# A change to a kernel

A Trainium2 kernel in Tile. Each change is traced through the code before it is run; then its result is given, and at the end why.

## The inputs

From the reference program:

~~~python
D_MODEL = 1024
BATCH = 1
SEQ = 256
DEPTH = 2
GRID_W = 64
CTX_LEN = 256
EPS = 1e-6
N_MOD = 6
F_GROUPS = 4
F_GROUP_DIM = 64
F_WIDTH = F_GROUPS * F_GROUP_DIM
NA_HEADS = 8
NA_HEAD_DIM = 64
NA_WIDTH = NA_HEADS * NA_HEAD_DIM
WIN_H = 8
WIN_W = 16
Q_BLOCK = 16
KEY_SPAN = Q_BLOCK + WIN_W
CONV_GROUPS = 4
CONV_GROUP_DIM = 64
CONV_WIDTH = CONV_GROUPS * CONV_GROUP_DIM
CONV_K = 3
N_BRANCH = 3
Q_OFF = F_WIDTH
K_OFF = Q_OFF + NA_WIDTH
V_OFF = K_OFF + NA_WIDTH
U_OFF = V_OFF + NA_WIDTH
B_OFF = U_OFF + CONV_WIDTH
C_OFF = B_OFF + CONV_WIDTH
G_OFF = C_OFF + CONV_WIDTH
PROJ_WIDTH = G_OFF + N_BRANCH * D_MODEL
SPLITS = (Q_OFF, K_OFF, V_OFF, U_OFF, B_OFF, C_OFF, G_OFF)
D_FF = 2816
N_EXPERTS = 8
TOP_K = 2
D_FF_EXPERT = 3584
N_DENSE = (DEPTH + 1) // 2
N_MOE = DEPTH // 2
kernel_name = "hybrid_fnet_natten_shortconv_moe_dit"
_drawn_inputs = setup_inputs
def setup_inputs(seed: int = 0) -> dict:
    key = jax.random.key(seed)
    ks = jax.random.split(key, 24)
    f32 = jnp.float32
    D = D_MODEL
    def nrm(k, shape, scale):
        return jax.random.normal(k, shape, f32) * scale
    return {
        "x": nrm(ks[0], (BATCH, SEQ, D), 1.0),
        "c": nrm(ks[1], (BATCH, D), 1.0),
        "ctx": nrm(ks[2], (BATCH, CTX_LEN, D), 1.0),
        "c_ctx": nrm(ks[3], (D,), 1.0),
        "norm1_g": 1.0 + nrm(ks[4], (DEPTH, D), 0.1),
        "norm2_g": 1.0 + nrm(ks[5], (DEPTH, D), 0.1),
        "w_ada": nrm(ks[6], (DEPTH, D, N_MOD * D), 0.5 * D ** -0.5),
        "b_ada": nrm(ks[7], (DEPTH, N_MOD * D), 0.01),
        "w_in": nrm(ks[8], (DEPTH, D, PROJ_WIDTH), D ** -0.5),
        "conv_w": nrm(ks[9], (DEPTH, CONV_K, CONV_WIDTH), CONV_K ** -0.5),
        "na_rpb": nrm(ks[10], (DEPTH, NA_HEADS, 2 * WIN_H - 1, 2 * WIN_W - 1), 0.1),
        "w_fourier": nrm(ks[11], (DEPTH, F_WIDTH, D), F_WIDTH ** -0.5),
        "w_na": nrm(ks[12], (DEPTH, NA_WIDTH, D), NA_WIDTH ** -0.5),
        "w_conv_out": nrm(ks[13], (DEPTH, CONV_WIDTH, D), CONV_WIDTH ** -0.5),
        "w_out": nrm(ks[14], (DEPTH, D, D), D ** -0.5),
        "ffn_w_gate": nrm(ks[15], (N_DENSE, D, D_FF), D ** -0.5),
        "ffn_w_up": nrm(ks[16], (N_DENSE, D, D_FF), D ** -0.5),
        "ffn_w_down": nrm(ks[17], (N_DENSE, D_FF, D), D_FF ** -0.5),
        "moe_router": nrm(ks[18], (N_MOE, D, N_EXPERTS), D ** -0.5),
        "moe_w_gate": nrm(ks[19], (N_MOE, N_EXPERTS, D, D_FF_EXPERT), D ** -0.5),
        "moe_w_up": nrm(ks[20], (N_MOE, N_EXPERTS, D, D_FF_EXPERT), D ** -0.5),
        "moe_w_down": nrm(ks[21], (N_MOE, N_EXPERTS, D_FF_EXPERT, D), D_FF_EXPERT ** -0.5),
        "final_g": 1.0 + nrm(ks[22], (D,), 0.1),
    }
def setup_inputs(seed=0):
    import zlib
    import numpy as np
    out = dict(_drawn_inputs(seed))
    spreads = {}
    factors = {}
    for name, (base, spread) in spreads.items():
        noise = np.random.default_rng([zlib.crc32(name.encode()), seed]).standard_normal(out[name].shape)
        drawn = base * np.exp(spread * noise) if base else spread * noise
        out[name] = jnp.asarray(drawn.astype(out[name].dtype))
    for name, factor in factors.items():
        out[name] = (out[name] * factor).astype(out[name].dtype)
    return out
~~~

## The kernel

This version passes the check below.

~~~python
from contextlib import ExitStack
import numpy as np
import concourse.bass as bass
import concourse.tile as tile
from concourse import mybir
F32 = mybir.dt.float32
F32R = mybir.dt.float32r
I32 = mybir.dt.int32
U32 = mybir.dt.uint32
AF = mybir.ActivationFunctionType
ALU = mybir.AluOpType
AX = mybir.AxisListType
P = 128
D = 1024
KD = 8
S = 256
T = 512
L = 2
GW = 64
EPS = 1e-6
FF = 22
FF_GROUPS = ((0, 8), (8, 8), (16, 6))
NE = 8
FE = 7
NEG = -1e30
RING = 6
MORE = 2
EARLY = (("cc", (KD, 2)), ("sel2", (2,)), ("g1", (L, KD)), ("bada", (L, 48)), ("ident", (P,)))
LATER = (("g2", (L, KD)), ("gf", (KD,)), ("convw", (L, 2, 3)), ("tri", (P,)), ("iot", (P,)),
         ("router", (KD, 32)), ("sel8", (NE,)))
FOURIER = (("cd", (S,)), ("cl", (2, S)), ("nsl", (2, S)))
class Stream:
    def __init__(self, net, plan, ahead, parts):
        self.net, self.plan, self.ahead, self.parts = net, plan, ahead, parts
        self.loaded, self.raws = 0, {}
        self.units = [(i, j) for i, (_, _, nu, _, _) in enumerate(plan) for j in range(nu)]
        self.at, self.made, self.ready = 0, 0, {}
    def load(self, upto):
        nc = self.net.nc
        while self.loaded < min(upto, len(self.plan)):
            _, src, _, n, pool = self.plan[self.loaded]
            t = pool.tile([P, 2048], F32, tag="raw", name="raw")
            nc.sync.dma_start(t[:, :n], src)
            self.raws[self.loaded] = t
            self.loaded += 1
    def make(self, upto):
        net = self.net
        while self.made < min(upto, len(self.units)):
            i, j = self.units[self.made]
            self.load(i + self.ahead)
            key, _, nu, n, _ = self.plan[i]
            raw = self.raws[i]
            if key[0] in ("a0", "ada", "at"):
                self.ready[self.made] = raw
            else:
                m = n // nu
                wh, wl = self.parts[self.made % len(self.parts)]
                h = wh.tile([P, 1024], F32R, tag="wh", name="wh")
                lo = wl.tile([P, 1024], F32R, tag="wl", name="wl")
                net.split(h[:, :m], lo[:, :m], raw[:, j * m:(j + 1) * m])
                self.ready[self.made] = (h, lo)
            if j == nu - 1:
                del self.raws[i]
            self.made += 1
    def next(self, *key):
        i, _ = self.units[self.at]
        assert self.plan[i][0] == key, (self.plan[i][0], key)
        self.make(self.at + len(self.parts))
        u = self.ready.pop(self.at)
        self.at += 1
        return u
class Net:
    def __init__(self, nc, tc, es, a):
        self.nc, self.tc, self.a = nc, tc, a
        pool = lambda name, bufs=1, **kw: es.enter_context(tc.tile_pool(name=name, bufs=bufs, **kw))
        self.cst = pool("cst")
        self.wraw = pool("wraw", 3)
        self.wh = pool("wh", 4)
        self.wl = pool("wl", 4)
        self.ps = pool("ps", 8, space=bass.MemoryType.PSUM)
        self.tmp = pool("tmp", 2)
    def bank(self):
        return self.ps.tile([P, 512], F32, tag="ps", name="ps")
    def t2(self):
        return self.tmp.tile([P, T], F32, tag="t2", name="t2", bufs=5)
    def split(self, h, lo, src):
        self.nc.scalar.copy(h, src)
        self.nc.vector.tensor_sub(lo, src, h.bitcast(F32))
    def mm3(self, ps, wh, wl, xh, xl, start, stop):
        nc = self.nc
        nc.tensor.matmul(ps, wh, xh, start=start, stop=False)
        nc.tensor.matmul(ps, wh, xl, start=False, stop=False)
        nc.tensor.matmul(ps, wl, xh, start=False, stop=stop)
    def unit_mm(self, todo, x, n0, n1, k0=0, nk=KD, ks=None):
        xh, xl = x
        for k in range(nk) if ks is None else ks:
            c = slice((k0 + k) * P, (k0 + k + 1) * P)
            for ps, (h, lo) in todo:
                self.mm3(ps[:, n0:n1], h[:, c], lo[:, c], xh(k)[:, n0:n1], xl(k)[:, n0:n1], k == 0, k == nk - 1)
def pairs(pool, n, name, dt, w=T, bufs=None):
    ts = [pool.tile([P, 2, w], dt, tag=f"w{w}", name=f"{name}{i}", bufs=bufs) for i in range((n + 1) // 2)]
    return lambda k: ts[k // 2][:, k % 2]
def side0():
    return [(("ada", 0, b), b, k) for b in (1, 2) for k in range(KD)]
def side1():
    return [(2 * i, 2 if i < 8 else 1) for i in range(24)]
def make_plan(a, net):
    plan = []
    add = lambda key, src, nu=2, n=2048: plan.append((key, src, nu, n, net.wraw))
    def mixing(l, side):
        w = a["w_in"][l]
        if l == 0:
            add(("a0", 0), a["w_a0"][0], 1)
            add(("v", l), w[0])
            add(("a0", 1), a["w_a0"][1], 1)
            add(("qk", l), w[2])
            add(("a0", 2), a["w_a0"][2], 1)
            add(("a0", 3), a["w_a0"][3], 1)
            add(("v", l), w[1])
            for k in range(4, KD):
                add(("a0", k), a["w_a0"][k], 1)
            add(("qk", l), w[3])
        else:
            for n, i in (("qk", 2), ("qk", 3), ("v", 0), ("v", 1)):
                add((n, l), w[i])
        for n, i in (("f", 6), ("qk", 4), ("u", 7), ("qk", 5), ("c", 9), ("b", 8)):
            add((n, l), w[i])
        for m in range(KD):
            add(("gb", l), a["w_gb"][l, 2 * m])
            add(("gb", l), a["w_gb"][l, 2 * m + 1])
            for key, b, k in side[2 * m:2 * m + 2]:
                add(key, a["w_ada"][k * P:(k + 1) * P, (b - 1) * 2048:b * 2048], 1)
        for g in range(4):
            add(("out", l), a["w_out"][l, g])
    mixing(0, side0())
    side = side1()
    for f0, nf in FF_GROUPS:
        for f in range(f0, f0 + nf):
            add(("gu",), a["w_gu"][f])
            for m, _ in side[f:f + 1]:
                add(("at", m), a["w_at"][m // 2], 1)
        for g in range(4):
            n = 2 * nf * P
            add(("dn",), a["w_dn"][g, :, f0 * P * 2:f0 * P * 2 + n], 2, n)
            if f0 + nf == FF:
                for m, _ in side[FF + g:FF + g + 1]:
                    add(("at", m), a["w_at"][m // 2], 1)
    mixing(1, [])
    return plan
def expert_plan(a, pools):
    plan, n = [], 0
    steps = [(e, f) for e in range(NE) for f in range(FE)]
    for i in range(len(steps) + 1):
        srcs = []
        if i < len(steps):
            e, f = steps[i]
            srcs += [(("g", e, f), a["moe_g"][e, f, hf]) for hf in range(2)]
            srcs += [(("u", e, f), a["moe_u"][e, f, hf]) for hf in range(2)]
        if i > 0:
            e, f = steps[i - 1]
            srcs += [(("d", e, f), a["moe_d"][e, f, hf]) for hf in range(2)]
        for key, src in srcs:
            plan.append((key, src, 2, 2048, pools[n % len(pools)]))
            n += 1
    return plan
def build(nc, tc, a, out):
    with ExitStack() as es:
        net = Net(nc, tc, es, a)
        cst, tmp = net.cst, net.tmp
        st = Stream(net, make_plan(a, net), 3, [(net.wh, net.wl)] * 4)
        def packed(name, parts, pool, eng):
            sizes = [int(np.prod(sh)) for _, sh in parts]
            t = pool.tile([P, sum(sizes)], F32, name=name)
            eng.dma_start(t, a[name])
            views, o = [], 0
            for (_, sh), n in zip(parts, sizes):
                v = t[:, o:o + n]
                if len(sh) == 2:
                    v = v.rearrange("p (a b) -> p a b", a=sh[0])
                if len(sh) == 3:
                    v = v.rearrange("p (a b c) -> p a b c", a=sh[0], b=sh[1])
                views.append(v)
                o += n
            return views
        cc, sel2, g1, bada, ident = packed("early", EARLY, cst, nc.scalar)
        res = cst.tile([P, KD, T], F32, name="res")
        for k in range(0, KD, 2):
            nc.sync.dma_start(res[:, k:k + 2], a["xT"][:, k:k + 2])
        ones = cst.tile([P, P], F32, name="ones")
        nc.vector.memset(ones, 1.0)
        eps = cst.tile([P, 1], F32, name="eps")
        nc.vector.memset(eps, EPS)
        cs = cst.tile([P, KD, 32], F32, name="cs")
        nc.vector.memset(cs, 0.0)
        nc.scalar.activation(cs[:, :, 0:2], cc, AF.Silu)
        mods = [cst.tile([P, 48, 2], F32, name=f"mod{l}") for l in range(L)]
        sc0 = cst.tile([P, KD, 2], F32, name="sc0")
        banks = {}
        def mod_first(k):
            w = st.next("a0", k)
            pm = net.bank()
            for kk in range(KD):
                q = kk % 4
                nc.tensor.matmul(pm[32 * q:32 * q + 32, :S], cs[:, kk, :], w[:, kk * S:(kk + 1) * S],
                                 start=kk < 4, stop=kk >= 4)
            row = net.t2()
            nc.vector.tensor_copy(row[:, :S], pm[:, :S])
            return pm, row
        def mod_first_end(k, pm, row):
            pt = pm[:, S:S + 4].rearrange("p (a b) -> p a b", a=2)
            for j in range(2):
                nc.tensor.matmul(pt[:, j], row[:, j * P:(j + 1) * P], sel2, start=True, stop=True)
            nc.vector.tensor_tensor(mods[0][:, k:k + KD + 1:KD], pt,
                                    bada[:, 0, k:k + KD + 1:KD, None].to_broadcast([P, 2, 2]), op=ALU.add)
            nc.vector.scalar_tensor_tensor(sc0[:, k], mods[0][:, KD + k], 1.0,
                                           g1[:, 0, k:k + 1].to_broadcast([P, 2]), op0=ALU.add, op1=ALU.mult)
        def mod_rows(l, b, k):
            if k == 0:
                banks[l, b] = net.bank()
            pm = banks[l, b]
            w = st.next("ada", l, b)
            for q in range(4):
                nc.tensor.matmul(pm[32 * q:32 * q + 32, :], cs[:, k, :], w[:, q * 512:(q + 1) * 512],
                                 start=k == 0, stop=k == KD - 1)
            if k < KD - 1:
                return
            row = net.t2()
            nc.vector.tensor_copy(row, pm)
            pt = net.bank()
            for j in range(4):
                nc.tensor.transpose(pt[:, j * P:(j + 1) * P], row[:, j * P:(j + 1) * P], ident)
            src = pt.rearrange("p (j q s) -> p j q s", j=4, q=4)
            for q in range(4):
                o = slice(b * 16 + q * 4, b * 16 + q * 4 + 4)
                nc.vector.tensor_tensor(mods[l][:, o, :], src[:, :, q, 0:2],
                                        bada[:, l, o, None].to_broadcast([P, 4, 2]), op=ALU.add)
        def mod_blocks(l, m, ns, csb, junk):
            w = st.next("at", m)
            for j in range(2):
                for s in range(ns):
                    nc.vector.tensor_tensor_reduce(junk, w[:, j * D:(j + 1) * D], csb[:, s], 1.0,
                                                   bada[:, l, m + j:m + j + 1], ALU.mult, ALU.add,
                                                   mods[l][:, m + j, s:s + 1])
        def scales(l, which, g, ns=2):
            t = cst.tile([P, KD, 2], F32, name=f"sc{l}{which}")
            nc.vector.scalar_tensor_tensor(
                t[:, :, :ns], mods[l][:, (3 * which + 1) * KD:(3 * which + 2) * KD, :ns], 1.0,
                g[:, l, :, None].to_broadcast([P, KD, ns]), op0=ALU.add, op1=ALU.mult)
            return t
        acc = cst.tile([P, T], F32, name="acc")
        LAT, CTX, ALL = (0, S), (S, T), (0, T)
        lastsq = {}
        def square(k, cols):
            c = slice(*cols)
            if k == 0:
                nc.scalar.activation(acc[:, c], res[:, 0, c], AF.Square)
                return
            sq = net.t2()
            nc.scalar.activation(sq[:, c], res[:, k, c], AF.Square)
            if k < KD - 1:
                nc.vector.tensor_add(acc[:, c], acc[:, c], sq[:, c])
            else:
                lastsq[cols] = sq
        def rms(parts):
            pm = net.bank()
            for t in range(2):
                for i, x in enumerate(parts):
                    nc.tensor.matmul(pm[:, t:t + 1], x[:, t * P:(t + 1) * P], ones[:, 0:1],
                                     start=i == 0, stop=i == len(parts) - 1)
            rt = tmp.tile([P, 2], F32, tag="rt", name="rt", bufs=2)
            nc.scalar.activation(rt, pm[:, 0:2], AF.Sqrt, bias=eps, scale=1.0 / D)
            nc.vector.reciprocal(rt, rt)
            return rt
        def spread(rt):
            d = tmp.tile([P, 2, P], F32, tag="dg", name="dg", bufs=1)
            for t in range(2):
                nc.vector.tensor_scalar(d[:, t], ident, rt[:, t:t + 1], None, op0=ALU.mult)
            pm = net.bank()
            nc.tensor.matmul(pm[:, :S], ones, d.rearrange("p a b -> p (a b)"), start=True, stop=True)
            return pm[:, :S]
        R = {}
        def rstd(cols):
            c = slice(*cols)
            R[cols[0]] = spread(rms([acc[:, c], lastsq[cols][:, c]]))
        def norm_chunk(l, which, sc, hx, k, cols):
            s, c = cols[0] // S, slice(*cols)
            hh, hl = hx[0](k)[:, c], hx[1](k)[:, c]
            t = net.t2()
            sh = mods[l][:, 3 * which * KD + k, s:s + 1]
            nc.vector.scalar_tensor_tensor(t[:, c], res[:, k, c], sc[:, k, s:s + 1], R[cols[0]],
                                           op0=ALU.mult, op1=ALU.mult)
            nc.scalar.activation(hh, t[:, c], AF.Identity, bias=sh)
            nc.vector.scalar_tensor_tensor(hl, t[:, c], sh, hh.bitcast(F32), op0=ALU.add, op1=ALU.subtract)
        def gated_add(l, which, m, pm, cols):
            for s in range(cols[0] // S, cols[1] // S):
                c = slice(s * S, s * S + S)
                nc.vector.scalar_tensor_tensor(
                    res[:, m, c], pm[:, c], mods[l][:, (3 * which + 2) * KD + m, s:s + 1], res[:, m, c],
                    op0=ALU.mult, op1=ALU.add)
        def project_out(l, which, unit, x, nk, m, cols, last):
            pm = net.bank()
            net.unit_mm([(pm, unit)], x, cols[0], cols[1], 0, nk)
            gated_add(l, which, m, pm, cols)
            if last:
                square(m, cols)
        def into_norm(l, which, key, x, nk, m0, start):
            us = [st.next(*key) for _ in range(2)]
            for j in range(2):
                project_out(l, which, us[j], x, nk, m0 + j, LAT, True)
            project_out(l, which, us[0], x, nk, m0, CTX, True)
            rstd(LAT)
            project_out(l, which, us[1], x, nk, m0 + 1, CTX, True)
        later = []
        def mixing(act, den, own, l, wide, beside=None):
            last = l == L - 1
            nq = S if last else T
            streams = (0,) if last else (0, 1)
            qpad = [den.tile([P, 2, nq], F32, name=f"qpad{i}") for i in range(2)]
            for t in qpad:
                nc.vector.memset(t[64:, 0], 0.0)
                nc.vector.memset(t[:64, 1], 0.0)
            hx = pairs(act, KD, "hh", F32R, T, wide), pairs(act, KD, "hl", F32R, T, wide)
            v = pairs(act, 4, "v", F32, T, wide)
            def project(unit, n):
                pm = net.bank()
                net.unit_mm([(pm, unit)], hx, 0, n)
                return pm
            def values(pv, unit, kk, i):
                (h, lo), k, c = unit, 2 * kk + i, slice(i * 512, i * 512 + 512)
                for t in range(4):
                    ts = slice(t * P, t * P + P)
                    net.mm3(pv[t], hx[0](k)[:, ts], hx[1](k)[:, ts], h[:, c], lo[:, c], k == 0, k == KD - 1)
            kts = {}
            def queries(c, pm):
                q = qpad[c % 2]
                nc.scalar.mul(q[:64, 0, :nq], pm[:64, :nq], 0.125)
                nc.scalar.mul(q[64:, 1, :nq], pm[64:, :nq], 0.125)
            def keys(c, pm):
                kts[c] = den.tile([P, T], F32, tag="kt", name="kt", bufs=2)
                nc.scalar.copy(kts[c], pm)
            def job_q(c):
                queries(c, project(st.next("qk", l), nq))
            def job_k(c):
                keys(c, project(st.next("qk", l), T))
            zf, zu, cx = (act.tile([P, 2, nq], F32, tag=f"w{nq}", name=n) for n in ("zf", "zu", "cx"))
            yfh, yfl = pairs(act, 2, "yfh", F32R, nq), pairs(act, 2, "yfl", F32R, nq)
            ych, ycl = pairs(act, 2, "ych", F32R, nq), pairs(act, 2, "ycl", F32R, nq)
            def job_f(c):
                nc.scalar.copy(zf[:, c, :nq], project(st.next("f", l), nq)[:, :nq])
            def job_u(c):
                nc.scalar.copy(zu[:, c, :nq], project(st.next("u", l), nq)[:, :nq])
            def job_c(c):
                pm = project(st.next("c", l), nq)
                u, x, w = zu[:, c], cx[:, c], later[2][:, l, c]
                nc.vector.tensor_mul(u[:, :nq], u[:, :nq], pm[:, :nq])
                nc.scalar.mul(x[:, :nq], u[:, :nq], w[:, 1:2])
                for s in streams:
                    b = s * S
                    nc.vector.scalar_tensor_tensor(x[:, b + 1:b + S], u[:, b:b + S - 1], w[:, 0:1],
                                                   x[:, b + 1:b + S], op0=ALU.mult, op1=ALU.add)
                    nc.vector.scalar_tensor_tensor(x[:, b:b + S - 1], u[:, b + 1:b + S], w[:, 2:3],
                                                   x[:, b:b + S - 1], op0=ALU.mult, op1=ALU.add)
            def job_b(c):
                pm = project(st.next("b", l), nq)
                x = cx[:, c, :nq]
                nc.vector.tensor_mul(x, x, pm[:, :nq])
                net.split(ych(c)[:, :nq], ycl(c)[:, :nq], x)
            gates = []
            def job_gate():
                pm = project(st.next("gb", l), nq)
                g = den.tile([P, nq], F32, tag="g", name="g", bufs=3)
                nc.scalar.activation(g, pm[:, :nq], AF.Sigmoid)
                gates.append(g)
            abs_ = {}
            four = []
            def fourier_a(s):
                cd = four[0]
                ab = abs_[s] = act.tile([P, 2, 512], F32, tag="w512", name="ab", bufs=wide)
                for t in range(2):
                    pm = net.bank()
                    for c in range(2):
                        nc.tensor.matmul(pm[:, c * S:(c + 1) * S], zf[:, c, s * S + t * P:s * S + t * P + P],
                                         cd, start=True, stop=True)
                    nc.scalar.copy(ab[:, t], pm)
            def fourier_b(s):
                ab, (_, cl, nsl) = abs_[s], four
                pm = net.bank()
                for c in range(2):
                    for t in range(2):
                        nc.tensor.matmul(pm[:, c * S:(c + 1) * S], ab[:, t, c * S:c * S + P], cl[:, t],
                                         start=t == 0, stop=False)
                        nc.tensor.matmul(pm[:, c * S:(c + 1) * S], ab[:, t, c * S + P:c * S + 2 * P], nsl[:, t],
                                         start=False, stop=t == 1)
                for c in range(2):
                    net.split(yfh(c)[:, s * S:s * S + S], yfl(c)[:, s * S:s * S + S], pm[:, c * S:(c + 1) * S])
            ah, al = pairs(act, 4, "ah", F32R, nq), pairs(act, 4, "al", F32R, nq)
            prob, pts = {}, {}
            def scores(c, s, j):
                nk = T if s == 0 else S
                k0 = T - nk
                if s == 0:
                    bias = den.tile([P, 2, S], F32, tag="bias", name="bias", bufs=2)
                    nc.gpsimd.dma_start(bias, a["bias"][l, 2 * c + j])
                banks = [net.bank() for _ in range(2)]
                for qt in range(2):
                    nc.tensor.matmul(banks[qt][:, :nk], qpad[c % 2][:, j, s * S + qt * P:s * S + qt * P + P],
                                     kts[c][:, k0:T], start=True, stop=True)
                ps = []
                for qt in range(2):
                    b = banks[qt]
                    if s == 0:
                        nc.vector.tensor_add(b[:, :S], b[:, :S], bias[:, qt])
                    m = tmp.tile([P, 4], F32, tag="sm", name="sm", bufs=6)
                    nc.vector.tensor_reduce(m[:, 0:1], b[:, :nk], axis=AX.X, op=ALU.max, negate=True)
                    p = net.t2()
                    nc.scalar.activation(p[:, :nk], b[:, :nk], AF.Exp, bias=m[:, 0:1], accum_out=m[:, 1:2])
                    nc.vector.reciprocal(m[:, 2:3], m[:, 1:2])
                    nc.vector.tensor_scalar(p[:, :nk], p[:, :nk], m[:, 2:3], None, op0=ALU.mult)
                    ps.append(p)
                prob[c, s, j] = ps
            def turned(c, s, j):
                n = (T if s == 0 else S) // P
                pt = pts[c, s, j] = act.tile([P, 4, S], F32, tag="w512", name="pt", bufs=wide)
                for qt in range(2):
                    p = prob[c, s, j][qt]
                    tr = net.bank()
                    for i in range(n):
                        nc.tensor.transpose(tr[:, i * P:(i + 1) * P], p[:, i * P:(i + 1) * P], ident)
                    cp = nc.scalar.copy if qt == 0 else nc.vector.tensor_copy
                    cp(pt[:, :n, qt * P:(qt + 1) * P], tr[:, :n * P].rearrange("p (a b) -> p a b", b=P))
            def weighted(c, s):
                nk = T if s == 0 else S
                k0 = (T - nk) // P
                po = net.bank()
                for i in range(nk // P):
                    for j in range(2):
                        nc.tensor.matmul(po[64 * j:64 * j + 64, :S],
                                         v(k0 + i)[:, (2 * c + j) * 64:(2 * c + j) * 64 + 64],
                                         pts[c, s, j][:, i, :], start=i == 0, stop=i == nk // P - 1)
                net.split(ah(c)[:, s * S:s * S + S], al(c)[:, s * S:s * S + S], po[:, :S])
            if l == 0:
                keep = act.tile([P, 2, T], F32, tag="w512", name="keep", bufs=wide)
                rts = [rms([acc[:, c0:c0 + S], lastsq[ALL][:, c0:c0 + S]]) for c0 in (0, S)]
                x = mod_first(0)
                for rt, c0 in zip(rts, (0, S)):
                    R[c0] = keep[:, 0, c0:c0 + S]
                    nc.vector.tensor_copy(R[c0], spread(rt))
                pv = [net.bank() for _ in range(4)]
                pq, pk = net.bank(), net.bank()
                vu, qk = {}, []
                def first(k):
                    values(pv, vu[k // 2], k // 2, k % 2)
                    net.unit_mm([(pq, qk[0]), (pk, qk[1])], hx, 0, T, ks=(k,))
                for k in range(KD):
                    if k:
                        x = mod_first(k)
                    if k == 0:
                        vu.update({0: st.next("v", l), 1: st.next("v", l)})
                    if k == 3:
                        vu.update({2: st.next("v", l), 3: st.next("v", l)})
                    if k == 1:
                        qk += [st.next("qk", l), st.next("qk", l)]
                    if k > 1:
                        first(k - 2)
                    mod_first_end(k, *x)
                    for cols in (LAT, CTX):
                        norm_chunk(l, 0, sc0, hx, k, cols)
                first(KD - 2)
                first(KD - 1)
                queries(0, pq)
                keys(0, pk)
                c0 = 1
            else:
                qk = [st.next("qk", l) for _ in range(4)]
                pb = [net.bank() for _ in range(4)]
                todo = list(zip(pb, qk))
                sc = scales(l, 0, g1)
                for k in range(KD):
                    norm_chunk(l, 0, sc, hx, k, LAT)
                    net.unit_mm(todo, hx, 0, S, ks=(k,))
                    if k == 3:
                        rstd(CTX)
                for k in range(KD):
                    norm_chunk(l, 0, sc, hx, k, CTX)
                    net.unit_mm(todo[1::2], hx, S, T, ks=(k,))
                for c in range(2):
                    queries(c, pb[2 * c])
                    keys(c, pb[2 * c + 1])
                pv = [net.bank() for _ in range(4)]
                for kk in range(4):
                    u = st.next("v", l)
                    for i in range(2):
                        values(pv, u, kk, i)
                c0 = 2
            for t in range(4):
                nc.scalar.copy(v(t), pv[t])
            if l == 0:
                later.extend(packed("later", LATER, cst, nc.sync))
            four.extend(packed("fourier", FOURIER, den, nc.sync))
            jobs = []
            if l == 0:
                jobs += [(job_q, 1), (job_k, 1)]
            jobs += [(job_f, 0), (job_f, 1), (job_q, 2), (job_k, 2), (job_u, 0), (job_u, 1), (job_q, 3), (job_k, 3),
                     (job_c, 0), (job_c, 1), (job_b, 0), (job_b, 1), (job_gate,), (job_gate,)]
            t = 2 * (2 - c0) + 1
            after = {t + 1: (fourier_a, 0), t + 2: (fourier_b, 0)}
            if not last:
                after.update({t + 3: (fourier_a, 1), t + 4: (fourier_b, 1)})
            groups = [(c, s, j) for c in range(4) for s in streams for j in range(2)]
            per = -(-len(jobs) // len(groups))
            done = 0
            def run(n):
                nonlocal done
                for f, *args in jobs[done:done + n]:
                    f(*args)
                    if done in after:
                        g, s = after[done]
                        g(s)
                    done += 1
            prev = None
            for g in groups:
                if prev:
                    turned(*prev)
                scores(*g)
                run(per)
                if prev and prev[2] == 1:
                    weighted(prev[0], prev[1])
                prev = g
            turned(*prev)
            job_gate()
            weighted(prev[0], prev[1])
            mh, ml = pairs(own, KD, "mh", F32R, nq), pairs(own, KD, "ml", F32R, nq)
            branches = (((yfh, yfl), 0, 2), ((ah, al), 2, 4), ((ych, ycl), 6, 2))
            side = side0() if l == 0 else []
            for m in range(KD):
                if m:
                    for _ in range(3):
                        job_gate()
                br = st.next("gb", l)
                for i in (0, 2, 1):
                    x, k0, nk = branches[i]
                    pm = net.bank()
                    net.unit_mm([(pm, br)], x, 0, nq, k0, nk)
                    nc.vector.tensor_mul(gates[i], gates[i], pm[:, :nq])
                g = gates[0]
                nc.vector.tensor_add(g, g, gates[2])
                nc.vector.tensor_add(g, g, gates[1])
                net.split(mh(m), ml(m), g)
                gates.clear()
                for (_, l_, b), _, k in side[2 * m:2 * m + 2]:
                    mod_rows(l_, b, k)
                if beside:
                    beside(m)
            return mh, ml
        def mixed(l, x, between=None):
            if l == 0:
                for m in range(KD - 2):
                    project_out(l, 0, st.next("out", l), x, KD, m, ALL, True)
                into_norm(l, 0, ("out", l), x, KD, KD - 2, None)
            else:
                for m in range(KD):
                    project_out(l, 0, st.next("out", l), x, KD, m, LAT, True)
                    between(m)
        def ffn(act, csb, junk, l):
            side = side1()
            sc = scales(l, 1, later[0])
            hx = pairs(act, KD, "hh", F32R), pairs(act, KD, "hl", F32R)
            for f0, nf in FF_GROUPS:
                ih, il = pairs(act, nf, "ih", F32R), pairs(act, nf, "il", F32R)
                for f in range(f0, f0 + nf):
                    pg, pu = net.bank(), net.bank()
                    ug, uu = st.next("gu"), st.next("gu")
                    if f == 0:
                        for i, cols in enumerate((LAT, CTX)):
                            for k in range(KD):
                                norm_chunk(l, 1, sc, hx, k, cols)
                                net.unit_mm([(pg, ug), (pu, uu)], hx, *cols, ks=(k,))
                                if cols == LAT and k == 3:
                                    rstd(CTX)
                    else:
                        net.unit_mm([(pg, ug)], hx, 0, T)
                        net.unit_mm([(pu, uu)], hx, 0, T)
                    sg = net.t2()
                    nc.scalar.activation(sg, pg, AF.Silu)
                    nc.vector.tensor_mul(sg, sg, pu)
                    net.split(ih(f - f0), il(f - f0), sg)
                    for m, ns in side[f:f + 1]:
                        mod_blocks(1, m, ns, csb, junk)
                end = f0 + nf == FF
                for m in range(KD - 2 if end else KD):
                    project_out(l, 1, st.next("dn"), (ih, il), nf, m, ALL, end)
                    if end and m % 2:
                        for b, ns in side[FF + m // 2:FF + m // 2 + 1]:
                            mod_blocks(1, b, ns, csb, junk)
                if end:
                    into_norm(l, 1, ("dn",), (ih, il), nf, KD - 2, None)
        for k in range(KD):
            square(k, ALL)
        with tc.tile_pool(name="den", bufs=1) as den, tc.tile_pool(name="act", bufs=22) as act:
            mixed(0, mixing(act, den, act, 0, 22))
        g2, gf, convw, tri, iot, router, sel8 = later
        late = lambda **kw: tc.tile_pool(reuse_waits="tile", **kw)
        with late(name="adm", bufs=1) as adm, late(name="ffn", bufs=24) as act:
            csb = adm.tile([P, 2, D], F32, name="csb")
            nc.gpsimd.dma_start(csb, a["cb"])
            nc.scalar.activation(csb, csb, AF.Silu)
            junk = adm.tile([P, D], mybir.dt.bfloat16, name="junk")
            ffn(act, csb, junk, 0)
        route_pool = es.enter_context(late(name="route", bufs=1, side="right"))
        route = Route(net, route_pool, res, mods[1], router, ident, ones, eps)
        with late(name="own", bufs=8, side="right") as own:
            with late(name="den1", bufs=1) as den, late(name="act1", bufs=9) as act:
                x = mixing(act, den, own, 1, 14, route.shifts)
            more = lambda **kw: es.enter_context(late(**kw))
            ring, hi2, lo2 = more(name="ring", bufs=RING), more(name="hi2", bufs=MORE), more(name="lo2", bufs=MORE)
            pre = more(name="pre", bufs=1)
            route.start(pre, scales(1, 1, g2, 1))
            mixed(1, x, route.chunk)
        mo = es.enter_context(late(name="mo", bufs=1))
        pools = [net.wraw] * 3 + [ring] * RING
        parts = [(net.wh, net.wl)] * 4 + [(hi2, lo2)] * MORE
        stream = lambda: Stream(net, expert_plan(a, pools), len(pools), parts)
        most, run = experts(net, pre, mo, res, mods[1], route, rms([acc[:, :S], lastsq[LAT]]),
                            ident, ones, tri, iot, sel8)
        def finish():
            sums = [net.bank() for _ in range(2)]
            for k in range(KD):
                sq = mo.tile([P, S], F32, tag="sq", name="sq", bufs=3)
                nc.scalar.activation(sq, res[:, k, :S], AF.Square)
                for t in range(2):
                    nc.tensor.matmul(sums[t][:, 0:1], sq[:, t * P:(t + 1) * P], ones[:, 0:1],
                                     start=k == 0, stop=k == KD - 1)
            rt = mo.tile([P, 2], F32, tag="frt", name="frt")
            for t in range(2):
                nc.scalar.activation(rt[:, t:t + 1], sums[t][:, 0:1], AF.Sqrt, bias=eps, scale=1.0 / D)
            nc.vector.reciprocal(rt, rt)
            rb = spread(rt)
            o = pre.tile([P, KD, S], F32, tag="y", name="o")
            for k in range(0, KD, 2):
                for j in range(2):
                    nc.vector.scalar_tensor_tensor(o[:, k + j], res[:, k + j, :S], gf[:, k + j:k + j + 1], rb,
                                                   op0=ALU.mult, op1=ALU.mult)
                nc.sync.dma_start(out[:, k:k + 2], o[:, k:k + 2])
        run(stream(), 0)
        finish()
        reg = nc.values_load(most[0:1, 0:1], min_val=0, max_val=S)
        with tc.If(reg > P):
            run(stream(), P)
            finish()
class Route:
    def __init__(self, net, pool, res, mods, router, ident, ones, eps):
        self.net, self.pool, self.res, self.mods, self.router = net, pool, res, mods, router
        self.ident, self.ones, self.eps = ident, ones, eps
        self.shift = pool.tile([P, D], F32, name="shift")
        self.bias = pool.tile([P, NE], F32, name="bias")
    def shifts(self, k):
        net, nc = self.net, self.net.nc
        if k == 0:
            self.pb = net.bank()
        if k % 4 == 0:
            self.ps = net.bank()
        t = self.pool.tile([P, P], F32, tag="shb", name="shb", bufs=1)
        nc.vector.tensor_scalar(t, self.ones, self.mods[:, 3 * KD + k, 0:1], None, op0=ALU.mult)
        nc.tensor.matmul(self.pb[:, :NE], t, self.router[:, k, :NE], start=k == 0, stop=k == KD - 1)
        nc.tensor.matmul(self.ps[:, k % 4 * P:(k % 4 + 1) * P], t, self.ident, start=True, stop=True)
        if k % 4 == 3:
            nc.scalar.copy(self.shift[:, (k - 3) * P:(k + 1) * P], self.ps)
        if k == KD - 1:
            nc.vector.tensor_copy(self.bias, self.pb[:, :NE])
    def start(self, pre, sc):
        self.sc = sc
        self.x = pre.tile([P, KD, S], F32, tag="y", name="x")
    def chunk(self, k):
        net, nc = self.net, self.net.nc
        if k == 0:
            self.part = net.bank()
            self.rows = [[net.bank() for _ in range(2)] for _ in range(2)]
        nc.vector.tensor_scalar(self.x[:, k], self.res[:, k, :S], self.sc[:, k, 0:1], None, op0=ALU.mult)
        q = k % 4
        if q == 3:
            for j in range(4):
                nc.tensor.matmul(self.part[32 * j:32 * j + 32, :S], self.router[:, k - 3 + j], self.x[:, k - 3 + j],
                                 start=k < 4, stop=k >= 4)
        for t in range(2):
            nc.tensor.transpose(self.rows[t][k // 4][:, q * P:(q + 1) * P], self.x[:, k, t * P:(t + 1) * P],
                                self.ident)
        if k == KD - 3:
            d = self.pool.tile([P, 1], F32, name="sqrt")
            nc.scalar.activation(d, self.eps, AF.Sqrt)
def experts(net, pre, mo, res, mods, route, rt, ident, ones, tri, iot, sel8):
    nc = net.nc
    part = mo.tile([P, S], F32, name="part")
    nc.vector.tensor_copy(part, route.part[:, :S])
    pl = net.bank()
    for t in range(2):
        nc.tensor.matmul(pl[:, t * NE:(t + 1) * NE], part[:, t * P:(t + 1) * P], sel8, start=True, stop=True)
    lg = mo.tile([P, 2, NE], F32, name="lg")
    for t in range(2):
        nc.vector.scalar_tensor_tensor(lg[:, t], pl[:, t * NE:(t + 1) * NE], rt[:, t:t + 1], route.bias,
                                       op0=ALU.mult, op1=ALU.add)
    top = mo.tile([P, 2, 8], F32, name="top")
    idx = mo.tile([P, 2, 8], U32, name="idx")
    idf = mo.tile([P, 2, 8], F32, name="idf")
    m1 = mo.tile([P, 2, NE], F32, name="m1")
    sel = mo.tile([P, 2, NE], F32, name="sel")
    for t in range(2):
        nc.vector.max(out=top[:, t], in_=lg[:, t])
    for t in range(2):
        nc.vector.max_index(out=idx[:, t], in_max=top[:, t], in_values=lg[:, t])
    nc.vector.tensor_copy(idf, idx)
    for t in range(2):
        nc.vector.tensor_scalar(m1[:, t], iot[:, :NE], idf[:, t, 0:1], None, op0=ALU.is_equal)
    for t in range(2):
        nc.vector.scalar_tensor_tensor(sel[:, t], iot[:, :NE], idf[:, t, 1:2], m1[:, t],
                                       op0=ALU.is_equal, op1=ALU.add)
    pp = net.bank()
    nc.tensor.matmul(pp[:, 0:NE], tri, sel[:, 0], start=True, stop=True)
    nc.tensor.matmul(pp[:, NE:2 * NE], ones, sel[:, 0], start=True, stop=False)
    nc.tensor.matmul(pp[:, NE:2 * NE], tri, sel[:, 1], start=False, stop=True)
    pos = mo.tile([P, 2, NE], F32, name="pos")
    nc.vector.tensor_copy(pos, pp[:, :2 * NE].rearrange("p (a b) -> p a b", a=2))
    rows = pre.tile([P, 2, D], F32, name="rows")
    for q in range(2):
        for t in range(2):
            x = rows[:, t, q * 512:(q + 1) * 512]
            nc.scalar.activation(x, route.rows[t][q], AF.Copy, scale=rt[:, t:t + 1])
            nc.gpsimd.tensor_tensor(x, x, route.shift[:, q * 512:(q + 1) * 512], op=ALU.add)
    def rest():
        w = mo.tile([P, 4, 2], F32, name="tw")
        nc.vector.tensor_sub(w[:, 0], top[:, :, 1], top[:, :, 0])
        nc.scalar.activation(w[:, 1], w[:, 0], AF.Exp)
        nc.vector.tensor_scalar(w[:, 2], w[:, 1], 1.0, None, op0=ALU.add)
        nc.vector.reciprocal(w[:, 2], w[:, 2])
        nc.vector.tensor_mul(w[:, 3], w[:, 1], w[:, 2])
        for t in range(2):
            nc.vector.tensor_sub(gate[:, t], sel[:, t], m1[:, t])
            nc.vector.tensor_scalar(gate[:, t], gate[:, t], w[:, 3, t:t + 1], None, op0=ALU.mult)
            nc.vector.scalar_tensor_tensor(gate[:, t], m1[:, t], w[:, 2, t:t + 1], gate[:, t],
                                           op0=ALU.mult, op1=ALU.add)
        pc = net.bank()
        for t in range(2):
            nc.tensor.matmul(pc[:, :NE], ones, sel[:, t], start=t == 0, stop=t == 1)
        m = mo.tile([P, 1], F32, name="m")
        nc.vector.tensor_reduce(m, pc[:, :NE], axis=AX.X, op=ALU.max)
        nc.vector.tensor_copy(most, m)
    gate = mo.tile([P, 2, NE], F32, name="gate")
    most = mo.tile([P, 1], I32, name="most")
    def prepare(e, base):
        of = mo.tile([P, 2, P], F32, tag="of", name="of", bufs=2)
        for t in range(2):
            if base:
                pb = mo.tile([P, 1], F32, tag="pb", name="pb", bufs=4)
                nc.vector.tensor_scalar(pb, pos[:, t, e:e + 1], -float(base), None, op0=ALU.add)
            else:
                pb = pos[:, t, e:e + 1]
            nc.vector.tensor_scalar(of[:, t], iot, pb, sel[:, t, e:e + 1], op0=ALU.is_equal, op1=ALU.mult)
        xh = mo.tile([P, KD, P], F32R, tag="xh", name="xh", bufs=2)
        xl = mo.tile([P, KD, P], F32R, tag="xl", name="xl", bufs=2)
        for q in range(2):
            pm = net.bank()
            for j in range(4):
                c = slice((4 * q + j) * P, (4 * q + j + 1) * P)
                for t in range(2):
                    nc.tensor.matmul(pm[:, j * P:(j + 1) * P], rows[:, t, c], of[:, t], start=t == 0, stop=t == 1)
            net.split(xh[:, 4 * q:4 * q + 4].rearrange("p a b -> p (a b)"),
                      xl[:, 4 * q:4 * q + 4].rearrange("p a b -> p (a b)"), pm)
        return xh, xl, of
    def prepare_end(e, of):
        pm = net.bank()
        for t in range(2):
            nc.tensor.transpose(pm[:, t * P:(t + 1) * P], of[:, t], ident)
        for t in range(2):
            nc.tensor.matmul(pm[:, 2 * P:2 * P + 1], of[:, t], gate[:, t, e:e + 1], start=t == 0, stop=t == 1)
        oht = mo.tile([P, S], F32R, tag="oht", name="oht", bufs=2)
        nc.vector.tensor_copy(oht, pm[:, :S])
        gs = mo.tile([P, 1], F32, tag="gs", name="gs", bufs=2)
        nc.vector.tensor_copy(gs, pm[:, 2 * P:2 * P + 1])
        return oht, gs
    def run(st, base):
        steps = [(e, f) for e in range(NE) for f in range(FE)]
        slots, py, sg, parts, ends = {0: prepare(0, base)}, {}, {}, {}, {}
        def gate_up(e, f, between):
            xh, xl, _ = slots[e]
            pg = [net.bank(), net.bank()]
            t = sg[e, f] = mo.tile([P, 512], F32, tag="esg", name="esg")
            for i, name in enumerate("gu"):
                for kk in range(4):
                    h, lo = st.next(name, e, f)
                    for j in range(2):
                        k, c = 2 * kk + j, slice(j * 512, j * 512 + 512)
                        net.mm3(pg[i], xh[:, k], xl[:, k], h[:, c], lo[:, c], k == 0, k == KD - 1)
                    if (i, kk) in between:
                        between[i, kk]()
                if i == 0:
                    nc.scalar.activation(t, pg[0], AF.Silu)
            nc.vector.tensor_mul(t, t, pg[1])
        def turn(e, f):
            pt = net.bank()
            for j in range(4):
                nc.tensor.transpose(pt[:, j * P:(j + 1) * P], sg[e, f][:, j * P:(j + 1) * P], ident)
            ih = mo.tile([P, 512], F32R, tag="ih", name="ih")
            il = mo.tile([P, 512], F32R, tag="il", name="il")
            net.split(ih, il, pt)
            parts[e, f] = ih, il
        def down(e, f):
            ih, il = parts.pop((e, f))
            if f == 0:
                py[e] = [net.bank(), net.bank()]
            for k in range(4):
                h, lo = st.next("d", e, f)
                kc = slice(k * P, k * P + P)
                for n in range(2):
                    c = slice(n * 512, n * 512 + 512)
                    net.mm3(py[e][n], ih[:, kc], il[:, kc], h[:, c], lo[:, c],
                            f == 0 and k == 0, f == FE - 1 and k == 3)
        def scatter(e):
            oht, gs = ends.pop(e)
            y = pre.tile([P, 2, D], F32R, tag="y", name="y")
            yh, yl = y[:, 0], y[:, 1]
            for n in range(2):
                c = slice(n * 512, n * 512 + 512)
                nc.scalar.activation(yh[:, c], py[e][n], AF.Copy, scale=gs)
                nc.vector.scalar_tensor_tensor(yl[:, c], py[e][n], gs, yh[:, c].bitcast(F32),
                                               op0=ALU.mult, op1=ALU.subtract)
            return yh, yl, oht
        def add(yh, yl, oht):
            for q in range(4):
                pm = net.bank()
                for j in range(2):
                    c = slice((2 * q + j) * P, (2 * q + j + 1) * P)
                    o = pm[:, j * S:(j + 1) * S]
                    nc.tensor.matmul(o, yh[:, c], oht, start=True, stop=False)
                    nc.tensor.matmul(o, yl[:, c], oht, start=False, stop=True)
                for j in range(2):
                    k = 2 * q + j
                    nc.vector.scalar_tensor_tensor(
                        res[:, k, :S], pm[:, j * S:(j + 1) * S], mods[:, 5 * KD + k, 0:1], res[:, k, :S],
                        op0=ALU.mult, op1=ALU.add)
        y = None
        for i, (e, f) in enumerate(steps):
            between = {}
            if i:
                between[0, 1] = lambda: turn(*steps[i - 1])
            if y:
                between[0, 3] = lambda: add(*y)
            if f == 4 and e < NE - 1:
                between[1, 1] = lambda: slots.update({e + 1: prepare(e + 1, base)})
            if f == 1:
                between[1, 1] = lambda: ends.update({e: prepare_end(e, slots[e][2])})
            if i == 0 and not base:
                between[1, 1] = rest
            gate_up(e, f, between)
            y = None
            if i:
                down(*steps[i - 1])
                if steps[i - 1][1] == FE - 1:
                    y = scatter(e - 1)
        turn(*steps[-1])
        down(*steps[-1])
        add(*scatter(NE - 1))
    return most, run
def layout(i):
    f = np.float32
    c = lambda x: np.ascontiguousarray(np.asarray(x))
    i = {k: np.asarray(v) for k, v in i.items()}
    a = {}
    chunk = lambda x: c(np.moveaxis(x.reshape(*x.shape[:-1], -1, P), -1, 0))
    xt = np.concatenate([i["x"][0], i["ctx"][0]], 0)
    a["xT"] = c(xt.reshape(T, KD, P).transpose(2, 1, 0))
    a["cc"] = c(np.stack([i["c"][0], i["c_ctx"]], 0).reshape(2, KD, P).transpose(2, 1, 0))
    a["g1"], a["g2"], a["gf"] = chunk(i["norm1_g"]), chunk(i["norm2_g"]), chunk(i["final_g"])
    a["bada"] = chunk(i["b_ada"])
    a["convw"] = c(i["conv_w"].reshape(L, 3, 2, P).transpose(3, 0, 2, 1))
    w = i["w_ada"]
    a["w_a0"] = c(w[0, :, :2 * D].reshape(KD, P, 2, KD, P).transpose(3, 1, 0, 2, 4).reshape(KD, P, 2048))
    a["w_ada"] = c(w[0, :, 2 * D:])
    a["w_at"] = c(w[1].T.reshape(24, 2, P, D).transpose(0, 2, 1, 3).reshape(24, P, 2048))
    a["cb"] = c(np.broadcast_to(np.stack([i["c"][0], i["c_ctx"]], 0)[None], (P, 2, D)))
    def units(w):
        k = w.shape[0] // P
        return w.reshape(k, P, -1, P).transpose(2, 1, 0, 3).reshape(-1, P, k * P)
    def paired(u):
        return c(u.reshape(-1, 2, P, u.shape[-1]).transpose(0, 2, 1, 3).reshape(-1, P, 2 * u.shape[-1]))
    win, wgb, wout = [], [], []
    for l in range(L):
        w = i["w_in"][l]
        q, k, v = w[:, 256:768], w[:, 768:1280], w[:, 1280:1792]
        vv = v.reshape(2, 4, P, 512).transpose(0, 2, 1, 3).reshape(2, P, 2048)
        rest = np.concatenate([w[:, 0:256], w[:, 1792:2560]], 1)
        qk = paired(np.stack([units(q), units(k)], 1).reshape(8, P, 1024))
        win.append(np.concatenate([vv, qk, paired(units(rest))], 0))
        g = units(w[:, 2560:]).reshape(3, KD, P, 1024)
        br = units(np.concatenate([i["w_fourier"][l], i["w_na"][l], i["w_conv_out"][l]], 0))
        wgb.append(paired(np.concatenate([g, br[None]], 0).transpose(1, 0, 2, 3).reshape(4 * KD, P, 1024)))
        wout.append(paired(units(i["w_out"][l])))
    a["w_in"], a["w_gb"], a["w_out"] = c(np.stack(win)), c(np.stack(wgb)), c(np.stack(wout))
    gu = np.stack([units(i["ffn_w_gate"][0]), units(i["ffn_w_up"][0])], 1).reshape(2 * FF, P, 1024)
    a["w_gu"] = paired(gu)
    dn = units(i["ffn_w_down"][0]).reshape(4, 2, P, FF, P)
    a["w_dn"] = c(np.concatenate(
        [dn[:, :, :, f0:f0 + n].transpose(0, 2, 1, 3, 4).reshape(4, P, 2 * n * P) for f0, n in FF_GROUPS], 2))
    a["router"] = np.zeros((P, KD, 32), f)
    a["router"][:, :, :NE] = i["moe_router"][0].reshape(KD, P, NE).transpose(1, 0, 2)
    for n, s in (("moe_g", "moe_w_gate"), ("moe_u", "moe_w_up")):
        w = i[s][0].reshape(NE, 2, 4, P, FE, 512)
        a[n] = c(w.transpose(0, 4, 1, 3, 2, 5).reshape(NE, FE, 2, P, 2048))
    w = i["moe_w_down"][0].reshape(NE, FE, 2, 2, P, D)
    a["moe_d"] = c(w.transpose(0, 1, 2, 4, 3, 5).reshape(NE, FE, 2, P, 2048))
    rows = S // GW
    t = np.arange(S)
    r, col = t // GW, t % GW
    dr = r[None, :] - r[:, None] + 7
    dc = np.clip(col[None, :] - col[:, None] + 15, 0, 30)
    cs = np.clip(col - 8, 0, GW - 16)[:, None]
    inside = (col[None, :] >= cs) & (col[None, :] < cs + 16)
    assert rows <= 8
    b = np.where(inside[None, None], i["na_rpb"][:, :, dr, dc], f(NEG)).astype(f)
    a["bias"] = c(b.reshape(L, 8, 2, P, S).transpose(0, 1, 3, 2, 4))
    dft = lambda n: 2 * np.pi * (np.outer(np.arange(n), np.arange(n)) % n) / n
    e2 = np.eye(2)
    a["cd"] = np.concatenate([np.kron(e2, np.cos(dft(64))), np.kron(e2, np.sin(dft(64)))], 1).astype(f)
    seq = lambda m: c((m / 128.0).astype(f).reshape(2, P, S).transpose(1, 0, 2))
    a["cl"], a["nsl"] = seq(np.cos(dft(S))), seq(-np.sin(dft(S)))
    a["ident"] = np.eye(P, dtype=f)
    sel2 = np.zeros((P, 2), f)
    sel2[0::32, 0], sel2[1::32, 1] = 1, 1
    a["sel2"] = sel2
    a["sel8"] = np.tile(np.eye(32, NE, dtype=f), (4, 1))
    a["tri"] = np.triu(np.ones((P, P), f), 1)
    a["iot"] = np.tile(np.arange(P, dtype=f), (P, 1))
    for name, parts in (("early", EARLY), ("later", LATER), ("fourier", FOURIER)):
        a[name] = np.concatenate([a.pop(n).reshape(P, -1) for n, _ in parts], 1)
    return a
def kernel(**inputs):
    import concourse.bacc as bacc
    from concourse.bass_utils import run_bass_kernel_spmd
    nc = bacc.Bacc("TRN2", target_bir_lowering=False, num_devices=1)
    arrays, aps = {}, {}
    for name, x in layout(inputs).items():
        arrays[f"in_{name}"] = x
        aps[name] = nc.dram_tensor(f"in_{name}", x.shape, mybir.dt.from_np(x.dtype), kind="ExternalInput").ap()
    out = nc.dram_tensor("out_0", (P, KD, S), F32, kind="ExternalOutput").ap()
    with tile.TileContext(nc) as tc:
        build(nc, tc, aps, out)
    r = run_bass_kernel_spmd(nc, [arrays], core_ids=[0])
    o = np.asarray(r.results[0]["out_0"])
    return np.ascontiguousarray(o.transpose(2, 1, 0)).reshape(1, S, D)
~~~

## The check

Each version is built for the chip and then run in the instruction-level simulator with its race detector on. The run must end, and the outputs must be finite and agree with the reference within bounds. A version can fail by a data race, a semaphore race, a deadlock, NaN or inf, wrong values, a read of memory that it has not written, or a refusal by the build. The simulator fills memory that was never written with NaN and refuses most reads of bytes that still belong to an earlier tile. Tile gives a tile its slot at its first write; tiles of one tag take their slots in the order in which the code first writes them, while other ready work may be reordered; a deadlock over slots is found when the kernel is built.

## Change 1, to the kernel above

~~~diff
--- before.py
+++ after.py
@@ -165,6 +165,7 @@
     return plan
 def build(nc, tc, a, out):
     with ExitStack() as es:
+        es.enter_context(tc.manual_schedule(engines={mybir.EngineType.PE}))
         net = Net(nc, tc, es, a)
         cst, tmp = net.cst, net.tmp
         st = Stream(net, make_plan(a, net), 3, [(net.wh, net.wl)] * 4)
~~~

### Trace

1. Single hunk: `es.enter_context(tc.manual_schedule(engines={mybir.EngineType.PE}))` is entered before `Net` and left last by the ExitStack. It touches no tile, tag, bank, shape, index or operand. By its name and argument it fixes TensorE's order to the order of the code and leaves the other engines free. Its body is not printed.

2. Data and semaphores. Does a fixed order remove an edge? No access is added, and dependencies are still tracked per tile. Tile generates the semaphores itself, and each data dependency still has the same producers. The arithmetic is unchanged too: `start`/`stop` flags follow the same code order, so no `first_mm` moves ahead of another group's matmul. What remains is whether some TensorE instruction, in code order, waits for a slot that only a later TensorE instruction can free.

3. Start, PSUM (8 banks). `mod_first(0)` takes one, and each `spread(rt)` one until copied to `keep`. From k=2, `first(0)` opens four `pv`, `pq` and `pk`: six. `mod_first(k)` adds a seventh, freed in `mod_first_end(k, *x)`. At k=7 there are seven still. Closed by count.

4. Start, `wh` (4). Units run a0_0, v0, v1, a0_1, qk0, qk1, a0_2, a0_3, v2, v3. At k=1 the second qk `next` emits the split of v2, a fifth tile. It waits for v0, read by `first(0)` and `first(1)`. Before `first(1)` TensorE meets only mod_first(1..3), their ends up to 2, and `first(0)`. These need raw tiles a0_1..a0_3 and `hx(0)`, `hx(1)`. The norm work for `hx(1)` comes after the v2 split in the code, but on ScalarE and VectorE, which stay free to run it first. Raw entry 5 (a0_3) takes the slot of an earlier a0 tile, so the chain moves. The later qk split waits for v2, read by `first(4)` and `first(5)`; mod_first(7) needs only its raw tile.

5. Attention, layer 0: 16 jobs over 16 groups, `per` = 1. `job_q(2)` is job 4, run after the scores of (1,0,0), when all four groups of c=0 have read `qpad[0]`. `job_k(3)` is job 9, in c=2, and kts[1] is finished. Layer 1: `per` = 2, q3/k3 follow the scores of (1,0,1), the last with c=1. `turned(*prev)` precedes `scores(*g)`, so two `t2` tiles per group fit in five.

6. The tight place: layer 0, tag `w512`, 22 slots. In the merge loop `hh`+`hl` hold 8, `yf`/`yc` 4, `ah`/`al` 4, and `mh`/`ml` grow by 2 on even m. After m=5 that is 22; m=6 asks for 24. So `net.split(mh(m), ml(m), g)` at m=6 must wait for readers in m=7, which come later in the code. Does TensorE stop before those readers?

7. By hand: the m=6 adds free gates[1] and gates[2]; gates[0] stays, held by the split. In m=7 two sigmoids get slots; the third gate's PSUM bank is held. Branch order is 0, 2, 1: banks for 0 and 1 are drained by their multiplies, and branch 2 waits. Held banks: gate 2, branch 2, and `banks[0, 2]` from `mod_rows`: three of 8. TensorE therefore completes every m=7 read of `hx`, `yf`, `yc`, `ah` in code order; none depends on the m=6 split. The 16 tiles become free, the split runs, then `project_out` reads `mh`. The gb units' `wh` slots are freed by earlier TensorE reads. The shortage resolves without TensorE reordering.

8. FFN, 24 slots: 8 for hx, 8 for the first group, 8 for the second; the third group's six reuse the first's, whose `dn` matmuls are earlier. At f=0, `pg`, `pu`, R[0], rms and R[S] make five banks. Layer 1 at k=3: four `pb`, R[0], rms and spread: seven.

9. Layer 1 `own`: 8 slots for 8 tiles. `route.chunk`: part, four rows, one `pm`: six banks.

10. Experts: single-slot `esg` is read by `turn` at (0,1) before the next Silu; `ih`/`il` are read by `down` before the next turn. `y` is read by `add` at (0,3) one step after `scatter`. Banks: two pg, two py, a transient. Stream order g, u, d equals use order. The `tc.If` body repeats it.

11. Forecast: the riskiest place is the 24-for-22 demand at m=6, closed by the m=7 projections writing PSUM banks without needing `mh`. No TensorE wait on a later TensorE instruction was found. The residual risk is the unseen context manager; a pass is expected, deadlock second.

Verdict before the run: it passes the check (chance of passing: 77 in 100).

### Result

The version passed the check.

## Why change 1 passed

A near version deadlocked:

~~~text
DeadlockException: Deadlock detected!
Tile bias_841 (needed by I-842, InstDMACopy from kernel.py::404) is waiting for a slot of tag 'bias' (without tag= or offset=, a tile's tag is its name) of pool 'den' (bufs=2); all of that tag's slots are held by bias_588, bias_652.
Tile ps_313 (needed by I-314, InstMatmult from kernel.py::205) is waiting for a slot of tag 'ps' (without tag= or offset=, a tile's tag is its name) of pool 'ps' (bufs=8); all of that tag's slots are held by ps_205, ps_206, ps_207, ps_208, ps_209, ps_210, ps_235, ps_270.
[cut]
~~~

From that version to this one:

~~~diff
--- before.py
+++ after.py
@@ -166,5 +166,5 @@
 def build(nc, tc, a, out):
     with ExitStack() as es:
-        es.enter_context(tc.manual_schedule(engines={mybir.EngineType.DVE}))
+        es.enter_context(tc.manual_schedule(engines={mybir.EngineType.PE}))
         net = Net(nc, tc, es, a)
         cst, tmp = net.cst, net.tmp
~~~

The rule comes from the code, and the message agrees: an engine held to code order must not meet an instruction that waits for a slot which only its own later work can free.

The tight place is the layer-0 start. At k=1, `qk += [st.next("qk", l), st.next("qk", l)]` emits the split of v2, the fifth `wl` tile for four slots. v0's slot frees only after `first(1)`, which needs `hx(1)`. The `norm_chunk` calls that write `hx(1)` stand at the end of that same trip.

With `EngineType.DVE` fixed, v2's `tensor_sub` blocks them and also `mod_first_end(1)`. The message fits: `ps_313` is wanted by `mod_first`'s matmul. Likely ps_205 to ps_210 are `pv`, `pq`, `pk`, ps_235 and ps_270 are the banks of `mod_first(1)` and `mod_first(2)`, and ps_313 is that of `mod_first(3)`. The printed part does not name `wl`. The bias wait is likely a consequence.

With `EngineType.PE` fixed, VectorE may run the norms first. TensorE's own order, `first(k - 2)` from k=2 on, needs v2 only at `first(4)`, so v0 is released in time.

On a chip. No chip run of this version is shown, and a pass in the simulator leaves that open.

The trace in hindsight. The forecast was right. Step 4 decided it: it found the fifth `wh` tile, its wait for v0, and the release by ScalarE and VectorE, "which stay free to run it first". The near version takes exactly that freedom from VectorE. Step 11 ranks the 24-for-22 demand at m=6 as riskiest; its count holds (8+4+4+6=22, then 24), but the near run points to step 4's place. Steps 1, 2 and 11 rest on the unprinted body of `manual_schedule`; the pass settles that doubt for TensorE here.

To carry over. When one engine is pinned to code order, look on that engine for a first write into a full tag whose slot is freed only through work that the same engine has later in the code, such as prefetch splits placed ahead of the norms that feed the releasing matmuls.
